# A change to a kernel

A Trainium2 kernel in raw Bass. Each change is traced through the code before it is run; then its result is given, and at the end why.

## The inputs

From the reference program:

~~~python
D_MODEL = 1024
BATCH = 1
SEQ = 256
DEPTH = 2
N_MEM = 256
POOL_WINDOWS = (2, 4, 8, 16)
N_POOL_GROUPS = 4
POOL_WIDTH = D_MODEL // 2
POOL_GROUP = POOL_WIDTH // N_POOL_GROUPS
CONV_WIDTH = D_MODEL // 2
CONV_K = 3
N_XHEADS = 4
XHEAD_DIM = D_MODEL // N_XHEADS
D_FF = 2816
N_EXPERTS = 8
TOP_K = 2
D_FF_EXPERT = 3584
EPS = 1e-6
N_DENSE = (DEPTH + 1) // 2
N_MOE = DEPTH // 2
IN_WIDTH = POOL_WIDTH + 3 * CONV_WIDTH + 2 * D_MODEL
kernel_name = "hybrid_pool_shortconv_xattn_moe"
_drawn_inputs = setup_inputs
def setup_inputs(seed: int = 0) -> dict:
    key = jax.random.key(seed)
    ks = jax.random.split(key, 32)
    f32 = jnp.float32
    def nrm(k, shape, fan_in):
        return jax.random.normal(k, shape, f32) * (fan_in ** -0.5)
    def gain(k, shape):
        return 1.0 + 0.05 * jax.random.normal(k, shape, f32)
    return {
        "x": jax.random.normal(ks[0], (BATCH, SEQ, D_MODEL), f32),
        "mem": jax.random.normal(ks[1], (BATCH, N_MEM, D_MODEL), f32),
        "g_mix": gain(ks[2], (DEPTH, D_MODEL)),
        "w_in": nrm(ks[3], (DEPTH, D_MODEL, IN_WIDTH), D_MODEL),
        "w_pool_group": nrm(ks[4], (DEPTH, N_POOL_GROUPS, POOL_GROUP, POOL_GROUP), POOL_GROUP),
        "pool_scale": gain(ks[5], (DEPTH, POOL_WIDTH)),
        "w_pool_out": nrm(ks[6], (DEPTH, POOL_WIDTH, D_MODEL), POOL_WIDTH),
        "conv_w": nrm(ks[7], (DEPTH, CONV_K, CONV_WIDTH), CONV_K),
        "w_conv_out": nrm(ks[8], (DEPTH, CONV_WIDTH, D_MODEL), CONV_WIDTH),
        "w_mix_out": nrm(ks[9], (DEPTH, D_MODEL, D_MODEL), D_MODEL),
        "g_xattn": gain(ks[10], (DEPTH, D_MODEL)),
        "g_mem": gain(ks[11], (DEPTH, D_MODEL)),
        "w_xq": nrm(ks[12], (DEPTH, D_MODEL, D_MODEL), D_MODEL),
        "w_xk": nrm(ks[13], (DEPTH, D_MODEL, D_MODEL), D_MODEL),
        "w_xv": nrm(ks[14], (DEPTH, D_MODEL, D_MODEL), D_MODEL),
        "w_xo": nrm(ks[15], (DEPTH, D_MODEL, D_MODEL), D_MODEL),
        "g_ffn": gain(ks[16], (DEPTH, D_MODEL)),
        "w_ff_gate": nrm(ks[17], (N_DENSE, D_MODEL, D_FF), D_MODEL),
        "w_ff_up": nrm(ks[18], (N_DENSE, D_MODEL, D_FF), D_MODEL),
        "w_ff_down": nrm(ks[19], (N_DENSE, D_FF, D_MODEL), D_FF),
        "w_router": nrm(ks[20], (N_MOE, D_MODEL, N_EXPERTS), D_MODEL),
        "w_e_gate": nrm(ks[21], (N_MOE, N_EXPERTS, D_MODEL, D_FF_EXPERT), D_MODEL),
        "w_e_up": nrm(ks[22], (N_MOE, N_EXPERTS, D_MODEL, D_FF_EXPERT), D_MODEL),
        "w_e_down": nrm(ks[23], (N_MOE, N_EXPERTS, D_FF_EXPERT, D_MODEL), D_FF_EXPERT),
        "g_final": gain(ks[24], (D_MODEL,)),
    }
def setup_inputs(seed=0):
    import zlib
    import numpy as np
    out = dict(_drawn_inputs(seed))
    spreads = {}
    factors = {'g_xattn': 3.273, 'g_mem': 2.887}
    for name, (base, spread) in spreads.items():
        noise = np.random.default_rng([zlib.crc32(name.encode()), seed]).standard_normal(out[name].shape)
        drawn = base * np.exp(spread * noise) if base else spread * noise
        out[name] = __import__('jax').numpy.asarray(drawn.astype(out[name].dtype))
    for name, factor in factors.items():
        out[name] = (out[name] * factor).astype(out[name].dtype)
    return out
~~~

## The kernel

This version passes the check below. Parts that the changes do not touch are left out, as marked.

~~~python
import concourse.bass as bass
from concourse import mybir
F32 = mybir.dt.float32
F32R = mybir.dt.float32r
I32 = mybir.dt.int32
ALU = mybir.AluOpType
ACT = mybir.ActivationFunctionType
AX_X = mybir.AxisListType.X
P = 128
EPS = 1e-6
UNIT = 2048
RAW = 6
SPL = 3
SG = 3
CAP = 32 * SG
# ... lines 16 to 18 left out
QP = P // 4
FIRST = 7
# ... lines 21 to 23 left out
STEADY = 6
ROUNDS = 2
def trunk(nc, a, out):
    SEQ, D = a["x"].shape[1:]
    DEPTH = a["w_in"].shape[0]
    NT, KD = SEQ // P, D // P
# ... lines 30 to 32 left out
    NE, DFE = a["w_e_gate"].shape[1], a["w_e_gate"].shape[3]
    NH = 4
    HD = D // NH
    C = 512
    WIDE = (512, 384)
    OVER = ROUNDS * NE
    COLS = NE - 1 + OVER + 1
# ... lines 40 to 87 left out
    place_of = {}
    def place(name, shape, dt, where=None):
        size = 4
        for s in shape[1:]:
            size *= s
        if where is None:
            where = at["top"]
            at["top"] += (size + 63) // 64 * 64
        place_of[name] = where
        return nc.alloc_sbuf_tensor_at(name, shape, dt, offset=where)
# ... lines 98 to 102 left out
    kT = place("kT", [P, KD, SEQ], F32)
# ... lines 104 to 119 left out
    ident = place("ident", [P, P], F32)
# ... lines 121 to 137 left out
    xm = place("mem_norm", [P, NT, D], F32, sc + 24576)
    rows = place("const_rows", [P, P], F32, sc + 8192)
    cg = place("c_gateT", [P, NG, SEQ], F32, sc)
    bg = place("b_gateT", [P, NG, SEQ], F32, sc + 4096)
    up = place("u_pool_pad", [P, NG, PAD + SEQ], F32, sc + 8192)
    s1 = place("win_sum1", [P, NG, PAD + SEQ], F32, sc + 12544)
    s2 = place("win_sum2", [P, NG, PAD + SEQ], F32, sc + 16896)
    pp = place("pooledT", [P, NG, SEQ], F32, sc + 21248)
    zc = place("conv_in_pad", [P, NG, CK - 1 + SEQ], F32, sc + 25344)
    qT = place("qT", [P, KD, SEQ], F32, sc)
    pr = place("probs", [P, NH, NT, SEQ], F32, sc + 8192)
    pT = place("probsT", [P, NH, NT, SEQ], F32, sc + 16384)
    Fh = place("ff_hi", [P, FT, SEQ], F32R, sc)
    Fl = place("ff_lo", [P, FT, SEQ], F32R, sc + FT * SEQ * 4)
    st2 = [place(f"ff_tmp{i}", [P, 4, SEQ], F32, sc + 22528 + 4096 * i) for i in range(2)]
    hg = place("h_tok", [P, NT, D], F32, place_of["kT"])
    m0 = moe_top
    def moe(name, shape, dt, region):
        t = place(name, shape, dt, region[0])
        n = 4
        for s in shape[1:]:
            n *= s
        region[0] += (n + 63) // 64 * 64
        assert region[0] <= region[1], name
        return t
    work = [m0, m0 + 6144]
    fixed = [m0 + 6144, m0 + 8192]
    small = [place_of["w_group"], place_of["w_group"] + 2048]
    tables = [place_of["act_tok1"], place_of["act_tok1"] + 2048]
    late = [place_of["a_hi"], place_of["a_hi"] + 8192]
    act_t = moe("act_tok", [P, SG * WIDE[0]], F32, work)
    y32 = place("y_slots", [P, D], F32, m0)
    gbc = place("g_rows", [P, D], F32, m0)
    iota = moe("iota_slots", [P, P], F32, fixed)
    tri = moe("strict_upper", [P, P], F32, fixed)
    ones = moe("ones", [P, P], F32, fixed)
    wr2 = moe("w_rout_parts", [P, KD, 2 * NE], F32R, fixed)
    rev = moe("rev_index", [P, NT, NE], F32, small)
    rt = [moe(f"route{i}", [P, NT, NE], F32, small) for i in range(6)]
    rc = [moe(f"route_c{i}", [P, NT], F32, small) for i in range(9)]
    lgt = moe("logits", [P, NT, NE], F32, small)
    pos = moe("rank", [P, NT, NE], F32, small)
    gate = moe("gate", [P, NT, NE], F32, small)
    posv = moe("rank_of_visit", [P, NT, COLS], F32, small)
    gatev = moe("gate_of_visit", [P, NT, COLS], F32, small)
    above, within = [moe(f"rank_{n}", [P, NT, NE], F32, small) for n in ("above", "within")]
    first = moe("first_spilled", [P, NT, 1], F32, small)
    table = [moe(f"table{i}", [P, NE, NE], F32, tables) for i in range(3)]
    row = [moe(f"row{i}", [P, NE], F32, tables) for i in range(7)]
    e_iota = moe("expert_iota", [P, NE], F32, tables)
    rank_of = moe("rank_of_visit_no", [P, NE], F32, tables)
    by_load = moe("rank_by_load", [P, NE], F32, tables)
    eid = moe("expert_of_visit", [P, NE], I32, tables)
# ... lines 191 to 202 stand in the diff
    order += [("gate", 0, k) for k in range(KD)] + [("up", 0, k) for k in range(KD)]
    order += [("gate", 1, k) for k in range(4)] + [("down", 0, k) for k in range(2)]
    TURN = len(order)
    order += [("gate", 1, k) for k in range(4, KD)] + [("up", 1, k) for k in range(KD)]
    order += [("down", 0, k) for k in range(2, 8)] + [("down", 1, k) for k in range(4)]
    BODY = len(order)
    def first_of(w, g):
        return order.index((w, g, 0))
    def end_of(w, g):
        return max(i for i, o in enumerate(order) if o[:2] == (w, g)) + 1
    def words(i):
        w, g, _ = order[i]
        return (2 * D, WIDE[1] // P * D)[g] if w == "down" else 4 * WIDE[g]
    span, unit_t = [], []
    for i in range(BODY):
        b0 = 0 if i in (0, TURN) else span[-1][1]
        span.append((b0, b0 + 4 * words(i)))
        assert ring + span[-1][1] <= ring_end
        unit_t.append(place(f"unit{i}", [P, words(i)], F32, ring + b0))
    assert span[TURN - 1][1] == span[-1][1] == ring_end - ring
    def covered(i):
        other = range(TURN, BODY) if i < TURN else range(TURN)
        return max(n for n in other if span[n][0] < span[i][1])
    names = """const_loaded mem_loaded mem_t1_loaded x_loaded wpg_loaded wrt_loaded gbc_loaded setup_done
        consts_done consts_used hi_ready lo_ready unit_used sumsq_ready rstd_ready xn_ready tp_done hi_evac
# ... lines 228 to 234 stand in the diff
    with contextlib.ExitStack() as ctx:
        ctx.enter_context(nc.sbuf_tensor("arena", [P, arena_size // 4], F32))
        ps = ctx.enter_context(nc.psum_tensor("ps", [P, 8, 512], F32))
        s = {n: ctx.enter_context(nc.semaphore(n)) for n in names}
# ... lines 239 to 242 left out
        def pair(c):
            b = 2 * (c % 3)
            return ps[:, b:b + 2, :].rearrange("p a b -> p (a b)")
        def tiles_of(c, n=4):
            return pair(c)[:, 0:n * SEQ].rearrange("p (d t) -> p d t", t=SEQ)
        def bank(b):
            return ps[:, b, :]
        class At:
            def __init__(self):
                self.u = self.c = self.q = self.n = self.h = 0
        def unit_view(t, u):
            _, _, nk, _, nn = units[u]
            return t[:, 0:nk * nn].rearrange("p (k n) -> p k n", k=nk)
# ... lines 256 to 261 stand in the diff
        GATHER_AFTER = BODY - 2
        def every(v, per, n):
            return v * per + n
        def groups_of(v):
            return SG - 1 if isinstance(v, int) and v in LIGHT else SG
        def landed(v):
            return every(v, 16, 16)
        def y_piece(g, q):
            return ps[q * QP:(q + 1) * QP, 6:8, :].rearrange("p a b -> p (a b)")[:, g * 256:(g + 1) * 256]
        def y_rows(g, q):
            return y32[g * QP:(g + 1) * QP, q * 256:(q + 1) * 256]
        def u_free(c):
            return c // 3 + 1
        with nc.Block() as block:
            @block.sync
            def _(sp):
# ... lines 278 to 309 left out
                sp.dma_start(gbc[:], a["g_ffn"][1:2, :].broadcast_to([P, D])).then_inc(s["gbc_loaded"], 16)
                def load_expert_unit(i, e):
                    w, g, k = order[i]
                    if w == "down":
                        r, n = WIDE[g] // P, words(i) // D
                        q, part = divmod(k, r // n)
                        r0 = 4 * WIDE[0] * g + q * WIDE[g]
                        src = a["w_e_down"][0][bass.ds(e, 1), r0:r0 + WIDE[g], :].rearrange("e (p r) n -> p (e r) n", r=r)
                        src = src[:, part * n:(part + 1) * n, :]
                        dst = unit_t[i][:].rearrange("p (r n) -> p r n", n=D)
                    else:
                        c0 = 4 * WIDE[0] * g
                        src = a["w_e_" + w][0][bass.ds(e, 1), k * P:(k + 1) * P, c0:c0 + 4 * WIDE[g]].rearrange("e p n -> p e n")
                        dst = unit_t[i][:].rearrange("p (r n) -> p r n", r=1)
                    sp.dma_start(dst, src).then_inc(moe_loaded[i], 16)
                def ring_wait(i, v):
                    n = covered(i) - (BODY if i < TURN else 0)
                    sp.wait_ge(s["unit_used"], every(v, BODY, U0 + n + 1))
# ... lines 328 to 365 left out
                sp.wait_ge(s["unit_used"], every(last, BODY, U0 + TURN + 1))
# ... lines 367 to 369 left out
            def _(pool):
# ... lines 371 to 462 left out
                pool.wait_ge(s["s_ready"], 1)
# ... lines 464 to 468 left out
                fill_columns(posv, float(CAP), above[:]).then_inc(s["table_ready"], 1)
# ... lines 470 to 474 left out
            def _(act):
                p = At()
                def copy(dst, src, scale=1.0):
                    return act.activation(dst, src, ACT.Copy, scale=scale)
                def split_to(u):
                    while p.u <= min(u, U0 - 1):
# ... lines 481 to 485 left out
                        copy(whi[n % SPL][:, 0:size], raw[n % RAW][:, 0:size]).then_inc(s["hi_ready"], 1)
# ... lines 487 to 504 left out
                def evac_norm(dst, row, lo=0, hi=KD // 2):
                    for kk in range(lo, hi):
                        act.wait_ge(s["tp_done"], p.q + 1)
                        src = bank(6 + p.q % 2).rearrange("p (k t) -> p k t", k=2)
# ... lines 509 to 528 left out
                copy(cT[:], bank(7)[:, 0:ROWS]).then_inc(s["consts_used"], 1)
# ... lines 530 to 538 left out
                for c in range(2):
# ... lines 540 to 542 left out
                    copy(kT[:, 4 * c:4 * c + 4, :], tiles_of(p.c)).then_inc(pair_free[p.c % 3], 1)
# ... lines 544 to 546 left out
                copy(cols(vv, 0), pair(p.c).rearrange("p (t n) -> p t n", t=NT)).then_inc(pair_free[p.c % 3], 1)
                p.c += 1
                for l in range(DEPTH):
                    ue += 2
                    chunk_in(ue)
                    copy(up[:, :, PAD:], tiles_of(p.c)).then_inc(pair_free[p.c % 3], 1)
# ... lines 553 to 555 left out
                    copy(cg[:, :, :], tiles_of(p.c)).then_inc(pair_free[p.c % 3], 1)
# ... lines 557 to 559 left out
                    copy(bg[:, :, :], tiles_of(p.c)).then_inc(pair_free[p.c % 3], 1)
                    p.c += 2
                    ue += 2
                    for i in range(4):
# ... lines 564 to 568 left out
                        if i == 1:
                            act.wait_ge(s["conv_ready"], l + 1)
                            copy(Bh[:, 4:8, :], cg[:, :, :]).then_inc(s["hi_evac"], 1)
# ... lines 572 to 580 left out
                    for c in range(2):
                        split_to(ue + 3 + c)
                        act.wait_ge(s["merged_f"], 2 * l + c + 1)
                        copy(Ah[:, 4 * c:4 * c + 4, :], gT[:, 4 * c:4 * c + 4, :]).then_inc(s["hi_evac"], 1)
# ... lines 585 to 595 left out
                    copy(cols(vv, 1), pair(p.c).rearrange("p (t n) -> p t n", t=NT)).then_inc(pair_free[p.c % 3], 1)
# ... lines 597 to 613 left out
                    for h in range(NH):
                        act.wait_ge(s["max_ready"], NH * l + h + 1)
                        src = bank(2 * ((p.c + h // 2) % 3) + h % 2).rearrange("p (t m) -> p t m", t=NT)
# ... lines 617 to 623 left out
                    def o_hi(h):
                        act.wait_ge(s["o_done"], NH * l + h + 1)
                        src = bank(2 * ((p.c + h // 2) % 3) + h % 2).rearrange("p (d t) -> p d t", d=2)
                        copy(Ah[:, 2 * h:2 * h + 2, :], src).then_inc(s["hi_evac"], 1)
# ... lines 628 to 641 left out
                    if l == DEPTH - 1:
                        act.wait_ge(s["wrt_loaded"], 16)
                        act.wait_ge(s["merged_ready"], 2 * DEPTH)
                        copy(wr2[:, :, 0:NE], wrt[:]).then_inc(s["wrh_ready"], 1)
# ... lines 646 to 659 left out
                    if l == 0:
                        for c in range(2):
# ... lines 662 to 665 left out
                            copy(kT[:, 4 * c:4 * c + 4, :], tiles_of(p.c)).then_inc(pair_free[p.c % 3], 1)
                            p.c += 1
                        for f in range(2):
                            for i, (c0, n) in enumerate(FCH):
# ... lines 670 to 678 left out
                                copy(Fh[:, 4 * i:4 * i + nf, :], st2[i % 2][:, 0:nf, :]).then_inc(s["hi_evac"], 1)
# ... lines 680 to 684 left out
                                x_sumsq.n += 1
                        x_sumsq()
                        ue += 2
                        norm_in(Ah, G_MIX + KD, ue)
# ... lines 689 to 698 stand in the diff
                    for q in range(2):
                        for g in range(n_groups):
                            ins = copy(y_rows(g, q), y_piece(g, q))
                    ins.then_inc(s["yact_done"], 1)
                    for c, done in enumerate(("yact_done", "ydve_done")):
                        act.wait_ge(s[done], every(v, 1, 1))
                        copy(yh[0:used, c * C:(c + 1) * C], y32[0:used, c * C:(c + 1) * C], gc[0:used, 0:1]).then_inc(s["yhi_ready"], 1)
                def silu(g, v, n_groups):
                    n = WIDE[g]
                    act.wait_ge(s["unit_used"], every(v, BODY, U0 + end_of("gate", g)))
                    if g:
                        act.wait_ge(s["t_done"], every(v, NG2, g))
                    else:
                        act.wait_ge(s["y_ready"], every(v, 2, 2))
                    act.activation(act_t[:, 0:n_groups * n].rearrange("p (h b c) -> p h b c", h=n_groups, c=P),
                                   ps[:, 0:n_groups, 0:n].rearrange("p h (c b) -> p h b c", c=P), ACT.Silu
                                   ).then_inc(s["silu_ready"], 1)
                def act_t_copy(g, v, n_groups):
                    w = n_groups * WIDE[g]
                    act.wait_ge(s["t_done"], every(v, NG2, g + 1))
                    copy(aT[g][:].rearrange("p f c -> p (f c)")[:, 0:w],
                         ps[:, 3:6, :].rearrange("p a b -> p (a b)")[:, 0:w]).then_inc(s["actT_ready"], 1)
                def visit(v, n_groups=SG, after_groups=SG):
                    y_hi(v, after_groups)
                    for g in range(NG2):
                        silu(g, v, n_groups)
                        act_t_copy(g, v, n_groups)
# ... lines 726 to 741 stand in the diff
                p = At()
                chain = [0]
                def link(ins):
                    chain[0] += 1
                    ins.then_inc(s["dve_chain"], 1)
                    dve.wait_ge(s["dve_chain"], chain[0])
                def split_to(u):
                    while p.u <= min(u, U0 - 1):
# ... lines 750 to 752 left out
                        dve.tensor_tensor(wlo[n % SPL][:, 0:size], raw[n % RAW][:, 0:size],
                                          whi[n % SPL][:, 0:size].bitcast(F32), ALU.subtract).then_inc(s["lo_ready"], 1)
                        p.u += 1
                def minus(dst, src, hi):
                    return dve.tensor_tensor(dst, src, hi.bitcast(F32), ALU.subtract)
# ... lines 758 to 760 left out
                def normalize(src, dst):
                    dve.wait_ge(s["rstd_ready"], p.n + 1)
                    for t in range(NT):
                        dve.tensor_scalar(dst[:, t, :], src[:, t, :], rstd[:, p.n, t:t + 1], None, ALU.mult
                                          ).then_inc(s["xn_ready"], 1)
                    p.n += 1
                def evac_norm(dst, hi, row, k0=0, k1=KD // 2):
                    for kk in range(k0, k1):
                        hi_wait()
                        src = bank(6 + p.q % 2).rearrange("p (k t) -> p k t", k=2)
                        for k in range(2):
                            n = 2 * kk + k
                            ins = dve.scalar_tensor_tensor(out=dst[:, n, :], in0=src[:, k, :],
                                                           scalar=cT[:, row + n:row + n + 1],
                                                           in1=hi[:, n, :].bitcast(F32), op0=ALU.mult, op1=ALU.subtract)
# ... lines 776 to 783 left out
                def x_add(ue):
# ... lines 785 to 788 left out
                    src = pair(p.c).rearrange("p (t n) -> p t n", t=NT)
                    if c == 0:
                        dve.tensor_tensor(cols(x, c), cols(x, c), src, ALU.add).then_inc(pair_free[p.c % 3], 1)
                    else:
                        for t in range(NT):
                            xs = x[:, t, C:]
# ... lines 795 to 814 left out
                for l in range(DEPTH):
# ... lines 816 to 826 left out
                    for g, w in enumerate(WINDOWS):
                        src = (s1, s2)[g % 2]
# ... lines 829 to 833 left out
                    for g in range(NG):
                        src = (s1, s2)[g % 2]
# ... lines 836 to 903 left out
                    for h in range(NH + 1):
                        if h < NH:
                            dve.wait_ge(s["scores_done"], NH * l + h + 1)
                            src = bank(2 * ((p.c + h // 2) % 3) + h % 2).rearrange("p (t m) -> p t m", t=NT)
# ... lines 908 to 922 left out
                    for h in range(NH):
                        hi_wait()
                        src = bank(2 * ((p.c + h // 2) % 3) + h % 2).rearrange("p (d t) -> p d t", d=2)
                        ins = minus(Al[:, 2 * h:2 * h + 2, :], src, Ah[:, 2 * h:2 * h + 2, :])
# ... lines 927 to 944 left out
                    if l == 0:
# ... lines 946 to 951 left out
                        for f in range(2):
                            for i, (c0, n) in enumerate(FCH):
# ... lines 954 to 968 left out
                                ue += 3
                                x_add(ue)
                        normalize(x, xn)
                        ue += 2
# ... lines 973 to 979 stand in the diff
                def h_rows(t):
                    dve.scalar_tensor_tensor(out=hg[:, t, :], in0=x[:, t, :], scalar=rstd[:, NORMS - 2, t:t + 1], in1=gbc[:],
                                             op0=ALU.mult, op1=ALU.mult).then_inc(s["hg_ready"], 1)
                h_rows(0)
                dve.wait_ge(s["setup_done"], 2)
                dve.wait_ge(s["logits_done"], 1)
                parts = bank(3)[:, 0:2 * NT * NE].rearrange("p (t h e) -> p t h e", t=NT, h=2)
# ... lines 987 to 989 left out
                def first_max(src, top, hot, tmp, r):
                    link(dve.tensor_reduce(top[:], src, AX_X, ALU.max))
                    for t in range(NT):
                        last = dve.scalar_tensor_tensor(out=tmp[:, t, :], in0=src[:, t, :], scalar=top[:, t:t + 1],
                                                        in1=rev[:, t, :], op0=ALU.is_equal, op1=ALU.mult)
                    link(last)
                    link(dve.tensor_reduce(r[:], tmp[:], AX_X, ALU.max))
                    for t in range(NT):
                        last = dve.tensor_scalar(hot[:, t, :], rev[:, t, :], r[:, t:t + 1], None, ALU.is_equal)
                    link(last)
                first_max(lg, rc[0], rt[0], rt[1], rc[4])
                link(dve.scalar_tensor_tensor(out=rt[2][:], in0=rt[0][:], scalar=-BIG, in1=lg, op0=ALU.mult, op1=ALU.add))
                first_max(rt[2][:], rc[1], rt[3], rt[1], rc[5])
                dve.tensor_tensor(rt[4][:], rt[0][:], rt[3][:], ALU.add).then_inc(s["hot_ready"], 1)
# ... lines 1004 to 1017 stand in the diff
                    for q in range(2, 4):
                        for g in range(n_groups):
                            ins = dve.tensor_copy(y_rows(g, q), y_piece(g, q))
                    ins.then_inc(s["ydve_done"], 1)
                    for c in range(2):
                        cc = slice(c * C, (c + 1) * C)
                        dve.wait_ge(s["yhi_ready"], every(v, 2, c + 1))
                        dve.scalar_tensor_tensor(out=yl[0:used, cc], in0=y32[0:used, cc], scalar=gc[0:used, 0:1],
                                                 in1=yh[0:used, cc].bitcast(F32), op0=ALU.mult, op1=ALU.subtract).then_inc(s["y_ready"], 1)
                def add_piece(n, v):
                    dve.wait_ge(s["sc_done"], every(v, 4, n + 1))
                    t, c = n // 2, n % 2
                    xs = x[:, t, c * C:(c + 1) * C]
                    dve.tensor_tensor(xs, xs, bank(SCATTER_BANKS[n]), ALU.add).then_inc(s["xadd_done"], 1)
                def slot_rows(v):
                    dve.wait_ge(s["ts_done"], every(v, 1, 1))
                    dve.tensor_copy(ST[:], bank(5)[:, 0:SEQ])
                    dve.tensor_copy(gc[:], bank(5)[:, SEQ:SEQ + 1]).then_inc(s["st_ready"], 1)
                def act_rows(g, v, n_groups):
                    n = WIDE[g]
                    dve.wait_ge(s["unit_used"], every(v, BODY, U0 + end_of("up", g)))
                    dve.wait_ge(s["silu_ready"], every(v, NG2, g + 1))
                    rows_ = act_t[:, 0:n_groups * n].rearrange("p (h b c) -> p h b c", h=n_groups, c=P)
                    dve.tensor_tensor(rows_, rows_, ps[:, 3:3 + n_groups, 0:n].rearrange("p h (c b) -> p h b c", c=P),
                                      ALU.mult).then_inc(s["act_ready"], 1)
                def visit(v, n_groups=SG, after_groups=SG, more=True):
                    y_lo(v, after_groups)
# ... lines 1045 to 1069 stand in the diff
                link(dve.tensor_tensor(rc[6][:], rc[3][:], rc[5][:], ALU.mult))
                for t in range(NT):
                    last = dve.tensor_scalar(rt[5][:, t, :], rt[3][:, t, :], rc[6][:, t:t + 1], None, ALU.mult)
                link(last)
# ... lines 1074 to 1077 left out
                for v in range(STEADY):
                    visit(v, groups_of(v), groups_of(v - 1))
                dve.wait_ge(s["visits_ready"], 1)
                last = dve.value_load(nvis[0:1, 0:1], min_val=NE - 1, max_val=NE - 1 + OVER)
                with dve.Fori(STEADY, last) as v:
                    visit(v)
                visit(last, groups_of(NE - 1), more=False)
            @block.tensor
            def _(pe):
# ... lines 1087 to 1093 left out
                def chunk_t(n_units, xs, ready, between=None):
                    take_pair()
                    o = tiles_of(p.c)
                    for j in range(n_units):
# ... lines 1098 to 1100 left out
                        for k in range(nk):
                            ready(k0 + k)
                            for d in range(nn // P):
                                for n, (wi, xi) in enumerate(PASSES):
# ... lines 1105 to 1179 left out
                pe.transpose(bank(7)[:, 0:P], rows[:], ident[:]).then_inc(s["consts_done"], 1)
# ... lines 1181 to 1192 left out
                for l in range(DEPTH):
# ... lines 1194 to 1297 left out
                    else:
                        ready = normed(p.q)
                        def transposes_x(lo, hi, landed):
                            for kk in range(lo, hi):
                                take_bank()
                                b = bank(6 + p.q % 2).rearrange("p (k t) -> p k t", k=2)
                                for t in range(NT):
                                    if kk == lo:
                                        landed(t)
                                    for k in range(2):
                                        n = 2 * kk + k
                                        ins = pe.transpose(b[:, k, t * P:(t + 1) * P], x[:, t, n * P:(n + 1) * P], ident[:])
# ... lines 1310 to 1319 left out
                        assert p.c % 3 == 1
                def logits(k):
                    ready(k)
                    for n, h in enumerate((Mh, Ml)):
                        for t in range(NT):
                            ins = pe.matmul(bank(3)[:, 2 * t * NE:2 * (t + 1) * NE], h[:, k, t * P:(t + 1) * P], wr2[:, k, :],
# ... lines 1326 to 1340 left out
                pe.wait_ge(s["hot_ready"], 1)
                sel = rt[4]
                both = sel[:].rearrange("p t e -> p (t e)")
                pe.matmul(bank(0)[:, 0:2 * NE], tri[:], both, start=True, stop=False, skip_group_check=True)
# ... lines 1345 to 1357 stand in the diff
                def gate_up(i, v, n_groups):
                    w_name, g, k = order[i]
                    n = WIDE[g]
                    b0 = 3 if w_name == "up" else 0
                    if k == 0 and w_name == "gate" and g:
                        pe.wait_ge(s["silu_ready"], every(v, NG2, g))
                    elif k == 0 and w_name == "up" and g == 0:
                        pe.wait_ge(s["xadd_done"], every(v, 4, 4))
                        pe.wait_ge(s["st_ready"], every(v, 1, 1))
                    elif k == 0 and w_name == "up":
# ... lines 1368 to 1378 stand in the diff
                    pe.wait_ge(s["act_ready"], every(v, NG2, g + 1))
                    o = ps[:, 3:6, :].rearrange("p a b -> p (a b)")
                    for f in range(n_groups * WIDE[g] // P):
                        ins = pe.transpose(o[:, f * P:(f + 1) * P], act_t[:, f * P:(f + 1) * P], ident[:])
                    ins.then_inc(s["t_done"], 1)
                def down(i, v, n_groups):
                    _, g, part = order[i]
                    r, n = WIDE[g] // P, words(i) // D
                    q0, b0 = divmod(part * n, r)
                    pe.wait_ge(s["actT_ready"], every(v, NG2, g + 1))
                    unit_landed(i, v)
                    w = unit_t[i][:].rearrange("p (r n) -> p r n", n=D)
                    o = ps[:, 6:8, :].rearrange("p a b -> p (a b)")
                    for k in range(n):
                        for h in range(n_groups):
                            lhs = aT[g][:, h * r + b0 + k, q0 * QP:(q0 + 1) * QP]
                            for q in range(4):
                                ins = pe.matmul(o[q * QP:(q + 1) * QP, h * 256:(h + 1) * 256], lhs,
                                                w[:, k, q * 256:(q + 1) * 256],
                                                start=g == 0 and part == 0 and k == 0 and h % 2 == 0,
# ... lines 1399 to 1405 stand in the diff
                        for m, y in enumerate((yh, yl)):
                            ins = pe.matmul(bank(b), ST[:, t * P:(t + 1) * P], y[:, c * C:(c + 1) * C],
                                            start=m == 0, stop=m == 1)
                        ins.then_inc(s["sc_done"], 1)
# ... lines 1410 to 1423 stand in the diff
                    for i in range(BODY):
                        (down if order[i][0] == "down" else gate_up)(i, v, n_groups)
                        if i == SCATTER_AFTER:
                            scatter(v)
                        if i == ST_AFTER:
                            slot_t(v)
# ... lines 1430 to 1437 stand in the diff
                last = pe.value_load(nvis[0:1, 0:1], min_val=NE - 1, max_val=NE - 1 + OVER)
                with pe.Fori(STEADY, last) as v:
                    visit(v)
                visit(last, groups_of(NE - 1), more=False)
        PIECES = [(c, t) for t in range(NT) for c in range(2)]
        with nc.Block() as block:
            @block.scalar
            def _(act):
                used = groups_of(NE - 1) * QP
                for q in range(2):
                    for g in range(groups_of(NE - 1)):
                        ins = act.activation(y_rows(g, q), y_piece(g, q), ACT.Copy)
                ins.then_inc(s["tail_y32"], 1)
                for c, done in enumerate(("tail_y32", "tail_y32d")):
                    act.wait_ge(s[done], 1)
                    act.activation(yh[0:used, c * C:(c + 1) * C], y32[0:used, c * C:(c + 1) * C], ACT.Copy, scale=gc[0:used, 0:1]
                                   ).then_inc(s["tail_y"], 1)
                for n, (c, t) in enumerate(PIECES):
                    act.wait_ge(s["tail_x"], n + 1)
                    act.activation(xn[:, t, c * C:(c + 1) * C], x[:, t, c * C:(c + 1) * C], ACT.Square,
# ... lines 1458 to 1460 left out
                act.activation(hg[:, 1, :], hg[:, 1, :], ACT.Copy, scale=rstd[:, 8, 1:2]).then_inc(s["tail_o1"], 1)
            @block.vector
            def _(dve):
                used = groups_of(NE - 1) * QP
                for q in range(2, 4):
                    for g in range(groups_of(NE - 1)):
                        ins = dve.tensor_copy(y_rows(g, q), y_piece(g, q))
                ins.then_inc(s["tail_y32d"], 1)
                for c in range(2):
                    dve.wait_ge(s["tail_y"], c + 1)
                    dve.scalar_tensor_tensor(out=yl[0:used, c * C:(c + 1) * C], in0=y32[0:used, c * C:(c + 1) * C], scalar=gc[0:used, 0:1],
                                             in1=yh[0:used, c * C:(c + 1) * C].bitcast(F32), op0=ALU.mult, op1=ALU.subtract
                                             ).then_inc(s["tail_yl"], 1)
                for n, (c, t) in enumerate(PIECES):
                    dve.wait_ge(s["tail_sc"], n + 1)
                    xs = x[:, t, c * C:(c + 1) * C]
                    dve.tensor_tensor(xs, xs, bank(n), ALU.add).then_inc(s["tail_x"], 1)
# ... lines 1478 to 1480 left out
                dve.scalar_tensor_tensor(out=hg[:, 0, :], in0=x[:, 0, :], scalar=rstd[:, 8, 0:1], in1=gfin[:],
                                         op0=ALU.mult, op1=ALU.mult).then_inc(s["tail_o"], 1)
                dve.tensor_tensor(hg[:, 1, :], x[:, 1, :], gfin[:], ALU.mult).then_inc(s["tail_xg"], 1)
            @block.gpsimd
            def _(pool):
                for t in range(NT):
                    one = slice(t, t + 1)
# ... lines 1488 to 1491 left out
                    pool.tensor_scalar(sst[:, 8, 1, one], sst[:, 8, 0, one], 1.0 / D, EPS, ALU.mult, ALU.add
                                       ).then_inc(s["tail_r"], 1)
                    pool.wait_ge(s["tail_r"], 3 * t + 2)
                    pool.tensor_tensor(rstd[:, 8, one], sst[:, 8, 1, one], mhalf[:, one], ALU.pow
                                       ).then_inc(s["tail_r"], 1)
                    pool.wait_ge(s["tail_r"], 3 * t + 3)
            @block.tensor
            def _(pe):
                for n, (c, t) in enumerate(PIECES):
                    pe.wait_ge(s["tail_yl"], c + 1)
                    for m, y in enumerate((yh, yl)):
                        ins = pe.matmul(bank(n), ST[:, t * P:(t + 1) * P], y[:, c * C:(c + 1) * C],
                                        start=m == 0, stop=m == 1)
                    ins.then_inc(s["tail_sc"], 1)
            @block.sync
            def _(sp):
                for t, done in enumerate(("tail_o", "tail_o1")):
                    sp.wait_ge(s[done], 1)
                    sp.dma_start(out[0, t * P:(t + 1) * P, :], hg[:, t, :]).then_inc(s["stored"], 16)
# ... lines 1511 to 1526 left out
~~~

## The check

Each version is built for the chip and then run in the instruction-level simulator with its race detector on. The run must end, and the outputs must be finite and agree with the reference within bounds. A version can fail by a data race, a semaphore race, a deadlock, NaN or inf, wrong values, a read of memory that it has not written, or a refusal by the build. The simulator fills memory that was never written with NaN and refuses most reads of bytes that still belong to an earlier tile. The race detector takes semaphore waits and drains, with what follows from them, as order. Queue order serves between TensorE's matmuls and transposes, except in the row-tile case below; on another engine it does not order a compute instruction's write after an earlier compute instruction's read, whatever the distance. It also counts as data races, when nothing orders them, two engines on one PSUM bank and 32-partition quadrant, reads included; two matmuls from different row tiles of one tiling mode into one bank and quadrant; and two Pool instructions in which different Q7 cores both read or both write the same 16 partitions, the cores being counted from each operand's start partition. A wait on an engine's compute instruction covers its earlier compute instructions. Most reads of SBUF or PSUM bytes last written under another tensor's name are refused, padding included.

## Change 1, to the kernel above

~~~diff
--- before.py
+++ after.py
@@ -191,12 +191,15 @@
     nvis = moe("last_visit", [P, 1], I32, tables)
     gc = moe("gate_slot", [P, 1], F32, tables)
     first_silu = moe("first_silu", [P, 1], F32, tables)
-    he = moe("h_slots", [P, KD, CAP], F32, late)
-    S = moe("sel_tok", [P, NT, P], F32, late)
-    ST = moe("sel_slot", [P, SEQ], F32R, late)
+    he = moe("h_slots", [P, KD, 2, CAP], F32, late)
+    S = moe("sel_tok", [P, NT, 2, P], F32R, late)
+    ST = place("sel_slot", [P, SEQ], F32R, place_of["strict_upper"])
+    assert place_of["ones"] == place_of["strict_upper"] + 512
+    h_hi = place("h_hi", [P, NT, D], F32R, place_of["mem_lo"])
+    h_lo = place("h_lo", [P, NT, D], F32R, place_of["kT"])
     yh = place("y_hi", [P, D], F32R, place_of["mem_hi"])
     yl = place("y_lo", [P, D], F32R, place_of["mem_hi"] + 4096)
-    aT = [place("actT", [P, SG * WIDE[0] // P, P], F32, place_of["mem_lo"]),
+    aT = [place("actT", [P, SG * WIDE[0] // P, P], F32, place_of["mem_hi"]),
           place("actT_end", [P, SG * WIDE[1] // P, P], F32, m0)]
     gfin = place("g_final_rows", [P, D], F32, ring)
     order = []
@@ -228,7 +231,7 @@
         pads_ready pooled_ready group_done conv_ready yc_ready merged_f merged_ready scores_done max_ready
         exp_done probs_ready o_done o_ready ff_ready dve_chain pool_chain wrh_ready wrl_ready
         x_half count_done hg_ready logits_done hot_ready gatev_ready sel_ready rank_done exp2_done visits_ready count_ready eid_ready table_ready gate_ready
-        zero_done t_done g_done sc_done ts_done silu_ready he0_ready he1_ready yact_done ydve_done yhi_ready act_ready
+        zero_done h_hi_ready h_lo_ready t_done g_done sc_done ts_done silu_ready he0_ready he1_ready yact_done ydve_done yhi_ready act_ready
         actT_ready y_ready xadd_done st_ready s_ready tail_y32 tail_y32d tail_y tail_yl tail_sc tail_x tail_ss tail_r
         tail_xg tail_o tail_o1 gfin_loaded stored""".split()
     import contextlib
@@ -256,6 +259,11 @@
         def cols(ap, c):
             return ap[:, :, c * C:(c + 1) * C]
         NG2 = len(WIDE)
+        PAIRED = range(0, STEADY, 2)
+        def half(v):
+            return 0 if isinstance(v, int) and v < STEADY and v % 2 else 1
+        def copies(v):
+            return every(v, 1, 1 + (half(v) == 0))
         T_AFTER = (end_of("up", 0) + 1, end_of("up", 1) + 1)
         SCATTER_AFTER, SCATTER_BANKS = 2, (3, 4, 6, 7)
         ST_AFTER = 4
@@ -689,10 +697,20 @@
                         chunk_in(ue)
                         copy(cols(vv, 0), pair(p.c).rearrange("p (t n) -> p t n", t=NT)).then_inc(pair_free[p.c % 3], 1)
                         p.c += 1
-                def gathered(v):
-                    act.wait_ge(s["g_done"], every(v, 2, 1))
-                    copy(he[:, 0:4, :], bank(3).rearrange("p (k c) -> p k c", c=P)[:, :, 0:CAP]
-                         ).then_inc(s["he0_ready"], 1)
+                def gathered(v, paired):
+                    act.wait_ge(s["g_done"], every(v, 2, 3 + paired) if paired is not None else 1)
+                    if paired:
+                        src = ps[:, 2:4, :].rearrange("p b (k h c) -> p b k h c", k=2, h=2)
+                        for hf in range(2):
+                            copy(he[:, 0:4, hf, :].rearrange("p (b k) c -> p b k c", b=2), src[:, :, :, hf, 0:CAP]
+                                 ).then_inc(s["he0_ready"], 1)
+                    elif paired is None:
+                        copy(he[:, 0:4, 1, :], bank(3).rearrange("p (k c) -> p k c", c=P)[:, :, 0:CAP]
+                             ).then_inc(s["he0_ready"], 1)
+                    else:
+                        src = ps[:, 2:4, :].rearrange("p b (k h c) -> p b k h c", k=2, h=2)
+                        copy(he[:, 0:4, 1, :].rearrange("p (b k) c -> p b k c", b=2), src[:, :, :, 1, 0:CAP]
+                             ).then_inc(s["he0_ready"], 1)
                 def y_hi(v, n_groups):
                     used = n_groups * QP
                     act.wait_ge(s["unit_used"], every(v, BODY, U0))
@@ -726,16 +744,18 @@
                 act.wait_ge(s["sel_ready"], 1)
                 act.activation(rc[3][:], rc[2][:], ACT.Exp).then_inc(s["exp2_done"], 1)
                 act.activation(first_silu[:], mhalf[:, 0:1], ACT.Silu)
-                gathered(0)
+                gathered(0, None)
+                copy(h_hi[:], hg[:]).then_inc(s["h_hi_ready"], 1)
                 act.wait_ge(s["zero_done"], 1)
                 for v in range(STEADY):
                     visit(v, groups_of(v), groups_of(v - 1))
-                    gathered(v + 1)
+                    if v in PAIRED:
+                        gathered(v, 1)
                 act.wait_ge(s["visits_ready"], 1)
                 last = act.value_load(nvis[0:1, 0:1], min_val=NE - 1, max_val=NE - 1 + OVER)
                 with act.Fori(STEADY, last) as v:
                     visit(v)
-                    gathered(v + 1)
+                    gathered(v, 0)
                 visit(last, groups_of(NE - 1))
             @block.vector
             def _(dve):
@@ -973,7 +993,6 @@
                         norm_in(Al, Ah, G_MIX + KD, ue)
                 for c in range(p.c - 3, p.c):
                     dve.wait_ge(free(c), u_free(c))
-                dve.memset(ST[:].bitcast(F32), 0.0)
                 evac_norm(Ml, Mh, G_FFN + KD, 2, 4)
                 dve.wait_ge(s["rstd_ready"], p.n + 1)
                 dve.wait_ge(s["gbc_loaded"], 16)
@@ -1004,14 +1023,20 @@
                 h_rows(1)
                 link(dve.tensor_tensor(rc[8][:], rc[1][:], rc[0][:], ALU.subtract))
                 dve.tensor_tensor(rc[2][:], rc[8][:], rstd[:, NORMS - 2, :], ALU.mult).then_inc(s["sel_ready"], 1)
-                def select(n, ranks):
+                def select(n, ranks, hf):
                     for t in range(NT):
-                        ins = dve.tensor_scalar(S[:, t, :], iota[:], ranks[:, t, n], None, ALU.is_equal)
+                        ins = dve.tensor_scalar(S[:, t, hf, :], iota[:], ranks[:, t, n], None, ALU.is_equal)
                     ins.then_inc(s["s_ready"], 1)
-                def gathered(v):
-                    dve.wait_ge(s["g_done"], every(v, 2, 2))
-                    dve.tensor_copy(he[:, 4:, :], bank(4).rearrange("p (k c) -> p k c", c=P)[:, :, 0:CAP]
-                                    ).then_inc(s["he1_ready"], 1)
+                def gathered(v, paired):
+                    dve.wait_ge(s["g_done"], every(v, 2, 4 + 2 * paired) if paired is not None else 2)
+                    if paired is None:
+                        dve.tensor_copy(he[:, 4:, 1, :], bank(4).rearrange("p (k c) -> p k c", c=P)[:, :, 0:CAP]
+                                        ).then_inc(s["he1_ready"], 1)
+                        return
+                    src = ps[:, 4:6, :].rearrange("p b (k h c) -> p b k h c", k=2, h=2)
+                    for hf in (range(2) if paired else (1,)):
+                        dve.tensor_copy(he[:, 4:, hf, :].rearrange("p (b k) c -> p b k c", b=2), src[:, :, :, hf, 0:CAP]
+                                        ).then_inc(s["he1_ready"], 1)
                 def y_lo(v, n_groups):
                     used = n_groups * QP
                     dve.wait_ge(s["unit_used"], every(v, BODY, U0))
@@ -1045,25 +1070,32 @@
                     for n in range(4):
                         add_piece(n, v)
                     slot_rows(v)
+                    if isinstance(v, int) and v == 0:
+                        dve.wait_ge(s["h_hi_ready"], 1)
+                        dve.tensor_tensor(h_lo[:], hg[:], h_hi[:].bitcast(F32), ALU.subtract).then_inc(s["h_lo_ready"], 1)
                     act_rows(0, v, n_groups)
-                    if more:
+                    paired = isinstance(v, int) and v in PAIRED
+                    if paired or (more and not isinstance(v, int)):
                         dve.wait_ge(s["table_ready"], 1)
-                        select(bass.ds(every(v, 1, 1), 1), posv)
+                        if paired:
+                            select(slice(v + 1, v + 2), posv, 0)
+                            select(slice(v + 2, v + 3), posv, 1)
+                        else:
+                            select(bass.ds(every(v, 1, 1), 1), posv, 1)
                     act_rows(1, v, n_groups)
-                    if more:
-                        gathered(every(v, 1, 1))
+                    if paired or (more and not isinstance(v, int)):
+                        gathered(v, 1 if paired else 0)
                 dve.wait_ge(s["rank_done"], 1)
                 rk = bank(0)[:, 0:NT * NE].rearrange("p (t e) -> p t e", t=NT)
                 link(dve.scalar_tensor_tensor(out=pos[:], in0=rk, scalar=1.0, in1=rt[4][:], op0=ALU.add,
                                               op1=ALU.mult))
-                select(slice(FIRST, FIRST + 1), pos)
+                select(slice(FIRST, FIRST + 1), pos, 1)
                 dve.wait_ge(s["count_done"], 1)
                 dve.tensor_copy(rt[1][:], bank(1)[:, 0:NT * NE].rearrange("p (t e) -> p t e", t=NT)
                                 ).then_inc(s["count_ready"], 1)
-                for y in (yh, yl):
-                    dve.memset(y[CAP:, :].bitcast(F32), 0.0)
+                dve.memset(ST[:].bitcast(F32), 0.0)
                 dve.memset(ps[:, 6:8, :], 0.0).then_inc(s["zero_done"], 1)
-                gathered(0)
+                gathered(0, None)
                 dve.wait_ge(s["exp2_done"], 1)
                 link(dve.tensor_scalar(rc[4][:], rc[3][:], 1.0, None, ALU.add))
                 link(dve.reciprocal(rc[5][:], rc[4][:]))
@@ -1345,13 +1377,25 @@
                 pe.matmul(bank(0)[:, NE:2 * NE], ones[:], sel[:, 0, :], start=False, stop=True, skip_group_check=True
                           ).then_inc(s["rank_done"], 1)
                 pe.matmul(bank(1)[:, 0:2 * NE], ones[:], both, start=True, stop=True).then_inc(s["count_done"], 1)
-                def gather(n):
-                    pe.wait_ge(s["s_ready"], n)
+                def gather_first():
+                    pe.wait_ge(s["s_ready"], 1)
                     for k in range(KD):
                         o = bank(3 + k // 4)[:, (k % 4) * P:(k % 4 + 1) * P]
                         for t in range(NT):
-                            ins = pe.matmul(o, hg[:, t, k * P:(k + 1) * P], S[:, t, :], start=t == 0, stop=t == NT - 1)
+                            ins = pe.matmul(o, hg[:, t, k * P:(k + 1) * P], S[:, t, 1, :].bitcast(F32),
+                                            start=t == 0, stop=t == NT - 1)
                         if k % 4 == 3:
+                            ins.then_inc(s["g_done"], 1)
+                def gather(n, paired):
+                    pe.wait_ge(s["s_ready"], n)
+                    pe.wait_ge(s["h_lo_ready"], 1)
+                    for k in range(KD):
+                        o = bank(2 + k // 2)[:, (k % 2) * 2 * P:(k % 2 + 1) * 2 * P]
+                        for m, h in enumerate((h_hi, h_lo)):
+                            for t in range(NT):
+                                ins = pe.matmul(o, h[:, t, k * P:(k + 1) * P], S[:, t, :, :].rearrange("p h c -> p (h c)"),
+                                                start=m == 0 and t == 0, stop=m == 1 and t == NT - 1)
+                        if k % 4 == 3 or (paired and k % 2):
                             ins.then_inc(s["g_done"], 1)
                 def unit_landed(i, v):
                     pe.wait_ge(moe_loaded[i], landed(v))
@@ -1368,11 +1412,12 @@
                         pe.wait_ge(s["actT_ready"], every(v, NG2, g))
                     unit_landed(i, v)
                     if w_name == "gate" and g == 0 and k % 4 == 0:
-                        pe.wait_ge(s[f"he{k // 4}_ready"], every(v, 1, 1))
+                        pe.wait_ge(s[f"he{k // 4}_ready"], copies(v))
                     w = unit_t[i]
+                    hf = half(v)
                     for h in range(n_groups):
                         for q in range(4):
-                            ins = pe.matmul(ps[q * QP:(q + 1) * QP, b0 + h, 0:n], he[:, k, h * QP:(h + 1) * QP],
+                            ins = pe.matmul(ps[q * QP:(q + 1) * QP, b0 + h, 0:n], he[:, k, hf, h * QP:(h + 1) * QP],
                                             w[:, q * n:(q + 1) * n], start=k == 0, stop=k == KD - 1, skip_group_check=True)
                     ins.then_inc(s["unit_used"], 1)
                 def act_t_(g, v, n_groups):
@@ -1399,7 +1444,7 @@
                                                 stop=i == BODY - 1 and k == n - 1, skip_group_check=True)
                     ins.then_inc(s["unit_used"], 1)
                 def scatter(v):
-                    pe.wait_ge(s["he1_ready"], every(v, 1, 1))
+                    pe.wait_ge(s["he1_ready"], copies(v))
                     pe.wait_ge(s["y_ready"], every(v, 2, 2))
                     for n, b in enumerate(SCATTER_BANKS):
                         t, c = n // 2, n % 2
@@ -1410,14 +1455,14 @@
                 def slot_t(v):
                     pe.wait_ge(s["gatev_ready"], 1)
                     for t in range(NT):
-                        pe.transpose(bank(5)[:, t * P:(t + 1) * P], S[:, t, :], ident[:])
+                        pe.transpose(bank(5)[:, t * P:(t + 1) * P], S[:, t, half(v), :].bitcast(F32), ident[:])
                     for t in range(NT):
-                        ins = pe.matmul(bank(5)[:, SEQ:SEQ + 1], S[:, t, :],
+                        ins = pe.matmul(bank(5)[:, SEQ:SEQ + 1], S[:, t, half(v), :].bitcast(F32),
                                         gatev[:, t, bass.ds(every(v, 1, 0), 1)], start=t == 0, stop=t == NT - 1)
                     ins.then_inc(s["ts_done"], 1)
                 keep_clock(4)
                 pe.wait_ge(s["hg_ready"], NT)
-                gather(1)
+                gather_first()
                 pe.wait_ge(s["zero_done"], 1)
                 pe.wait_ge(s["count_ready"], 1)
                 def visit(v, n_groups=SG, more=True):
@@ -1430,8 +1475,10 @@
                         for g in range(NG2):
                             if i == T_AFTER[g]:
                                 act_t_(g, v, n_groups)
-                        if more and i == GATHER_AFTER:
-                            gather(every(v, 1, 2))
+                        if i == GATHER_AFTER and isinstance(v, int) and v in PAIRED:
+                            gather(v + 3, 1)
+                        elif i == GATHER_AFTER and more and not isinstance(v, int):
+                            gather(every(v, 1, 2), 0)
                 for v in range(STEADY):
                     visit(v, groups_of(v))
                 pe.wait_ge(s["visits_ready"], 1)
~~~

### Trace

1. Hunks in order.
- Buffers: `he` becomes [P,8,2,96] and `S` [P,2,2,128] F32R. `ST` moves onto `strict_upper`/`ones`. `h_hi` lies on `mem_lo` and `h_lo` on `kT`. `aT[0]` moves from `mem_lo` to `mem_hi`.
- Names: two semaphores, `h_hi_ready` and `h_lo_ready`.
- Helpers: `PAIRED` = 0,2,4; `half`, `copies`.
- ACT: `gathered(v, paired)`, a copy into `h_hi`, and calls only on paired or loop visits.
- DVE: the `ST` memset moves later; `select` takes a half; `gathered` reads banks 4-5; `h_lo` is made in visit 0. The memset of `yh[CAP:]`, `yl[CAP:]` is removed.
- PE: `gather_first` into banks 3-4; `gather` into banks 2-5; `gate_up`, `scatter` and `slot_t` use `half` and `copies`.

2. Does `late` hold the two larger tensors? `he` takes 8·2·96·4 = 6144 bytes and `S` takes 2·2·128·4 = 2048, together 8192. The region is exactly 8192, and `assert region[0] <= region[1]` accepts equality. `ST` needs 256·4 = 1024 bytes, which is `tri` (512) plus `ones` (512).

3. Is `ST` cleared while `tri` or `ones` is still read? Their last printed user is the matmul that increments `count_done`. DVE waits `dve.wait_ge(s["count_done"], 1)` before the memset. TensorE matmuls complete in program order, so the earlier rank matmuls are covered too.

4. `h_lo` shares bytes with `hg`. The subtraction reads each `hg` element at the address it writes, with an equal layout, and one DVE instruction does it. The other readers of `hg` are `gather_first` on PE and the ACT copy. DVE has passed `ts_done` of visit 0, which PE issues after `gather_first`, and has waited `h_hi_ready`. PE reads `h_lo` only after `h_lo_ready`. The dead `mem_lo` bytes under `h_hi` are written in full by `copy(h_hi[:], hg[:])` after `g_done` 1, late in the PE stream.

5. Counts of `s_ready`. The first select gives 1. Visit 0 adds two, making 3, and `gather(v + 3, 1)` waits 3. Visit 2 makes 5 and waits 5; visit 4 makes 7 and waits 7. Loop visit 6 adds one, making 8, and waits every(6,1,2) = 8. These agree.

6. Counts of `g_done`. `gather_first` gives 1, 2. A paired gather increments at k=1,3,5,7. In visit 0 these are 3,4,5,6; ACT waits 4 (banks 2-3 finished) and DVE waits 6. Visit 2 reaches 10, with waits every(2,2,4) = 8 and every(2,2,6) = 10. Visit 4 reaches 14, with waits 12 and 14. Visit 6 gives 15, 16, and the waits are 15 and 16.

7. Counts of `he0_ready`. The first copy gives 1, and visit 0 waits 1. Visit 0 adds two, making 3. Visit 1 has half 0 and `copies` = 3; visit 2 waits 3. Visit 4 ends at 7; visit 5 waits 7 and visit 6 waits 7. Visit 6 makes 8, and visit 7 waits 8. `he1_ready` runs the same way.

8. Could a later select overwrite an `S` half that `slot_t` still needs? Visit 1 reads half 0, and no select runs in visit 1. Visit 2 reads half 1, and its selects follow `slot_rows`, which waits `ts_done`. The order holds.

9. Is bank 2 free when `gather` writes it? `gather` comes after unit BODY-2, a down unit of group 1. That unit waited `actT_ready` for g=1, so ACT had finished silu(1) on banks 0-2 and the copy out of banks 3-5. Each start matmul clears its own bank's bits, and the other 256-column group there is either complete or not begun. The sum of four matmuls per group stays intact.

10. Is the timing of `aT[0]` over `yh`/`yl` safe? `actT` covers 12·128·4 = 6144 bytes: all of `y_hi` (4096) and the first 2048 of `y_lo`. ACT writes it after `t_done`, which follows `scatter` on PE. `y_hi` is written after `unit_used` reaches U0 + v·BODY, when every down matmul of the former visit is finished. No race arises.

11. What about the contents of those bytes? `actT` is written on all 128 partitions. `y_hi` writes `yh[0:used, ...]` and `y_lo` writes `yl[0:used, ...]`, with `used` = n_groups·32, at most 96. The scatter still issues `pe.matmul(bank(b), ST[:, t * P:(t + 1) * P], y[:, c * C:(c + 1) * C], ...)` and so reads 128 partitions. Who writes rows 96 to 127 as `y_hi`? Only `dve.memset(y[CAP:, :].bitcast(F32), 0.0)` did in the printed code, and it is gone.

12. In visit 0, unit 2 is followed by `scatter(0)`. Rows 96-127 of `y_hi` then hold what was last stored under another name, `mem_hi` being the first tenant there. Lines before the visits are partly left out, so could a hidden memset close this? It could not close visit 1. In visit 0 `act_t_copy(0, ...)` has written `actT` over partitions 0 to 127. In visit 1 only rows up to 95 become `y_hi` again, and `scatter(1)` reads rows 96-127 with `actT` bytes. Between them the printed `y_hi` and `y_lo` contain no write of those rows. A visit after a LIGHT one has `used` = 64 and exposes rows 64-95 as well.

13. Does a zero in `ST` excuse the read? `ST` rows past 96 come from `S` compared with a 128-wide `iota`, whose fill is left out. Even a zero stationary row does not keep the moving operand from being read. If ranks above 96 do match there, the sum would also be wrong, but that lies behind the refused read.

14. Weighing: the counters, banks and reused regions close. The fault is the full-partition read of `yh`/`yl` without the zeroed rows. It is met on every schedule, at `scatter(0)` or at the latest `scatter(1)`. The forecast is a refusal for reading bytes that belong to another tensor, ahead of any numeric comparison.

Verdict before the run: it reads memory that it has not written, or goes out of bounds (chance of passing: 8 in 100).

### Result

The version read memory that it had not written, or went out of bounds.

~~~text
RuntimeError: Attempt to read data for sbuf tensor y_hi_156 (id: 113) accessed memory that's potentially conflicting with
  - mem_hi_51 (line 97, 
~~~

## Trying a fix

Steps 11 and 12 found it: `y_hi_156` is `yh`, and `mem_hi_51` still owns its rows 96 to 127 at `scatter(0)`. The message is cut after line 97. Every visit and the tail must zero rows from `used` up, because `actT` refills them each visit.

~~~diff
--- before.py
+++ after.py
@@ -1041,4 +1041,6 @@
                     used = n_groups * QP
                     dve.wait_ge(s["unit_used"], every(v, BODY, U0))
+                    for y in (yh, yl):
+                        dve.memset(y[used:, :].bitcast(F32), 0.0)
                     for q in range(2, 4):
                         for g in range(n_groups):
@@ -1510,4 +1512,6 @@
             def _(dve):
                 used = groups_of(NE - 1) * QP
+                for y in (yh, yl):
+                    dve.memset(y[used:, :].bitcast(F32), 0.0)
                 for q in range(2, 4):
                     for g in range(groups_of(NE - 1)):
~~~

Each scatter now reads `yh` and `yl` with all 128 partitions written under their own names. The clears follow the former visit's last `actT` read through `unit_used`, touch rows disjoint from the ACT writes, and precede `y_ready` or `tail_yl`, which PE awaits. No count or size changes. What remains is a fault hidden behind the first, perhaps in left-out users of `tri`, `ones` or `hg`; the printed counters close, so passing is likely. Chance of passing: 84 in 100.

The patched version passed the check.

The run confirms that zeroed padding rows suffice for the check; the patched version was not run on a chip. The fault is cured, with added DVE clears. "Every visit and the tail must zero rows" is too strong: leaving those rows out of the contraction would also serve, and `actT` never covers the last 2048 bytes of `yl`. "through `unit_used`" fits the visits; the tail clears have no such wait and rest on the end of the first `nc.Block()`.

## Why change 1 failed

The check's rule on bytes last written under another tensor's name decides the case. Before the change, the one memset of `y[CAP:, :]` was enough, because `actT` lay on `mem_lo` and nothing in the visits overwrote those rows.

On a chip, harm is unclear (not run). From visit 1 on the rows hold `actT` data. A zero `ST` row removes finite leftovers, but a rank matching a slot of 96 or more would add them to `x`. The fills of `iota` and the ranks are left out.

The trace in hindsight. The forecast was right, and by the real cause; steps 11 and 12 decided it. One false statement, in step 1: ACT "calls only on paired or loop visits"; `gathered(0, None)` also runs before any visit, as step 7 itself counts. The recounted semaphores, banks and bytes of steps 2 and 5 to 7 hold. The message favours `scatter(0)`, though it names no instruction, and answers step 12's question about a hidden memset. Step 13's doubt about ranks above 96 rests on left-out fills; in the patched version such a row meets zeros in `yh` and `yl`. The trace did not mention the tail matmuls, which had the same full read.

To carry over. When a change removes a memset of padding rows or puts another tensor on their bytes, compare the bytes each instruction reads, partitions and columns alike, with those its producers write under that name, tail block included.
